# Transformer block: neighborhood attention, gated linear attention, gated feed-forward layer

A Trainium2 kernel in Tile, and a series of changes to it. Each change is traced through the code, then its result is given.

The kernel projects normalised tokens into attention and gated-linear-attention inputs kept in DRAM, runs both branches, merges them through `w_out`, and ends with a gated feed-forward layer. In the printed matmuls each fp32 operand is split into a high and a low F32R part, by `hi_lo` or, for `yh` and `yl`, in line, and three PE matmuls per step accumulate in PSUM. The gate and up products use seven half-size block products, P1 to P7: `sums` builds left-hand combinations in `stg`, `put` writes split pages of these and of plain blocks into tag "y" of `yp` (its opening is left out; it is taken to have just the eight slots that `yt` fills), and the right-hand blocks stand in `bp` and `tpl`. Work of the first group starts inside the `w_out` scope, where its raw pages lie in `wop`. Tile derives the waits for data from tile accesses, and a slot or a closed pool's bytes pass on only after all accessors of the earlier tile are done.

## The inputs

The reference program's inputs, by name, type and shape:

~~~text
x: float32 [1, 1024, 1024]
c: float32 [1, 1024]
ctx: float32 [1, 256, 1024]
c_ctx: float32 [1024]
w_mod: float32 [1, 1024, 6144]
b_mod: float32 [1, 6144]
norm1_g: float32 [1, 1024]
norm2_g: float32 [1, 1024]
w_in: float32 [1, 1024, 5152]
na_q_norm_g: float32 [1, 64]
na_k_norm_g: float32 [1, 64]
na_rpb: float32 [1, 8, 15, 31]
gla_w_alpha: float32 [1, 2, 16, 256]
gla_b_alpha: float32 [1, 2, 256]
gla_norm_g: float32 [1, 128]
w_branch_na: float32 [1, 512, 1024]
w_branch_gla: float32 [1, 512, 1024]
w_out: float32 [1, 1024, 1024]
w_ffn_gate: float32 [1, 1024, 2816]
w_ffn_up: float32 [1, 1024, 2816]
w_ffn_down: float32 [1, 2816, 1024]
~~~

## The kernel

This version passes the check below. Parts that the changes do not touch are left out, as marked.

~~~python
from contextlib import ExitStack
import numpy as np
import concourse.bass as bass
import concourse.tile as tile
from concourse import mybir
from concourse.masks import make_identity
from concourse._compat import with_exitstack
F32 = mybir.dt.float32
F32R = mybir.dt.float32r
AF = mybir.ActivationFunctionType
ALU = mybir.AluOpType
AX = mybir.AxisListType
PSUM = bass.MemoryType.PSUM
DRAM = bass.MemoryType.DRAM
P = 128
D = 1024
T = 1024
TC = 256
KT = D // P
NT = T // P
NTC = TC // P
ROWS = 16
GW = 64
NAH = 8
GH = 4
DFF = 2816
EPS = 1e-6
HD = 2
NPB = 3
NPH = 2
NPREP = 1
NORM_ACT = 1
NF = lambda i: i and i % 3 == 0
GATE = (None,) * 10
F0 = 3
FS = (2, 2, 2, 4)
FP = (3, 3, 2, 0)
FO = (2, 2, 2, 2)
BIG = 1e30
NKEEP = 14
NX = 2
NX2 = 8
NRW = 3
NA = 5
NTAIL = (2, 4)
@with_exitstack
def hybrid_block_kernel(
# ... lines 48 to 65 left out
    w_gla: bass.AP,
    w_out: bass.AP,
    w_gate: bass.AP,
    w_up: bass.AP,
# ... lines 70 to 77 left out
):
    nc = tc.nc
    PE, ACT, DVE, POOL, SP = nc.tensor, nc.scalar, nc.vector, nc.gpsimd, nc.sync
    dram = ctx.enter_context(tc.tile_pool(name="dram", bufs=1, space=DRAM))
    q_d = dram.tile([T, D], F32, name="q_d")
    k_d = dram.tile([T, D], F32, name="k_d")
    v_d = dram.tile([T, 512], F32, name="v_d")
    kc_d = dram.tile([TC, D], F32, name="kc_d")
    vc_d = dram.tile([TC, 512], F32, name="vc_d")
    gqk_d = dram.tile([T, D], F32, name="gqk_d")
    gv_d = dram.tile([T, 512], F32, name="gv_d")
    gkc_d = dram.tile([TC, 512], F32, name="gkc_d")
    gvc_d = dram.tile([TC, 512], F32, name="gvc_d")
    og_d = dram.tile([512, T], F32, name="og_d")
    ma_d = dram.tile([D, T], F32, name="ma_d")
    mb_d = dram.tile([D, T], F32, name="mb_d")
    ona_d = dram.tile([512, T], F32, name="ona_d")
    ogl_d = dram.tile([512, T], F32, name="ogl_d")
    x2_d = dram.tile([T, D], F32, name="x2_d")
    z_d = dram.tile([64, T + TC], F32, name="z_d")
    mod_d = dram.tile([4, D], F32, name="mod_d")
    a_d = dram.tile([DFF, T], F32, name="a_d")
    const = ctx.enter_context(tc.tile_pool(name="const", bufs=1))
    rawp = ctx.enter_context(tc.tile_pool(name="rawp", bufs=3))
    small = ctx.enter_context(tc.tile_pool(name="small", bufs=3))
    stg = ctx.enter_context(tc.tile_pool(name="stg", bufs=3))
    def pool(name, bufs=1, side="left", space=None):
        kw = {"space": space} if space is not None else {}
        return tc.tile_pool(name=name, bufs=bufs, side=side, reuse_waits="tile", **kw)
    def page(name, dt=F32, cols=512, tag="st"):
        return stg.tile([P, cols], dt, tag=tag, name=name)
    ident = const.tile([P, P], F32, name="ident")
    make_identity(nc, ident)
    ones = const.tile([P, 2], F32, name="ones")
    DVE.memset(ones, 1.0)
    nhalf = const.tile([P, 16], F32, name="nhalf")
    DVE.memset(nhalf, -0.5)
    cs_in = const.tile([P, KT, 2], F32, name="cs_in")
    SP.dma_start(cs_in, cT)
    sel_sb = const.tile([P, 2], F32, name="sel_sb")
    SP.dma_start(sel_sb, sel)
    n1_sb = const.tile([P, KT], F32, name="n1_sb")
    SP.dma_start(n1_sb, n1)
    n2_sb = const.tile([P, KT], F32, name="n2_sb")
    bcol = const.tile([P, 16], F32, name="bcol")
    SP.dma_start(bcol, b_col)
    qg_sb = const.tile([P, 1], F32, name="qg_sb")
    kg_sb = const.tile([P, 1], F32, name="kg_sb")
    qgn = const.tile([P, 1], F32, name="qgn")
    cs = const.tile([P, KT, 32], F32, name="cs")
    DVE.memset(cs, 0.0)
    cth = const.tile([P, KT, 2], F32, name="cth")
# ... lines 130 to 134 left out
    def hi_lo(hi, lo, src, lo_eng=None, after=None):
        c = ACT.copy(hi, src)
        if after is not None:
            tc.add_manual_dep(c.ins, marks[after].ins.name, sched, reason="order")
        (lo_eng or DVE).tensor_tensor(lo, src, hi.bitcast(F32), op=ALU.subtract)
    def load_page(pl, src, k0, per, ncols, tag, scale_row=None, lo_eng=None, after=None):
        raw = rawp.tile([P, per, ncols], F32, tag="raw", name="raw")
        SP.dma_start(raw, src[k0 * P:(k0 + per) * P, :].rearrange("(k p) n -> p k n", p=P))
        if scale_row is not None:
            POOL.tensor_tensor(raw, raw, scale_row.unsqueeze(1).broadcast_to([P, per, ncols]), op=ALU.mult)
        hi = pl.tile([P, per, ncols], F32R, tag=tag, name="w_hi")
        lo = pl.tile([P, per, ncols], F32R, tag=tag, name="w_lo")
        hi_lo(hi, lo, raw, lo_eng, after)
        return hi, lo
    def load_w(pl, src, nk, ncols, tag="w", **kw):
        per = 1024 // ncols
        pages = [load_page(pl, src, k0, per, ncols, tag, **kw) for k0 in range(0, nk, per)]
        return (lambda k: pages[k // per][0][:, k % per, :]), (lambda k: pages[k // per][1][:, k % per, :])
    def cut(w, s):
        return (lambda k: w[0](k)[:, s]), (lambda k: w[1](k)[:, s])
    def mm3(ps, ks, st, mv, first=True, last=True):
        sh, sl = st
        vh, vl = mv
        ks = list(ks)
        for k in ks:
            PE.matmul(ps, sh(k), vh(k), start=first and k == ks[0], stop=False)
            PE.matmul(ps, sh(k), vl(k), start=False, stop=False)
            PE.matmul(ps, sl(k), vh(k), start=False, stop=last and k == ks[-1])
    def rms_scale(ss, n):
        w = ss.shape[1]
        r = small.tile([P, w], F32, tag=f"r{w}", name="r")
        DVE.tensor_scalar(r, ss, 1.0 / n, EPS, op0=ALU.mult, op1=ALU.add)
        POOL.tensor_tensor(r, r, nhalf[:, 0:w], op=ALU.pow)
        return r
    s1 = ExitStack()
    hp = s1.enter_context(pool("hp"))
    wp = s1.enter_context(pool("wp", 8))
    hh = hp.tile([P, KT, T], F32R, name="hh")
    hl = hp.tile([P, KT, T], F32R, name="hl")
    with ExitStack() as sa:
        hcp = sa.enter_context(pool("hcp"))
        hch = hcp.tile([P, KT, TC], F32R, name="hch")
        hcl = hcp.tile([P, KT, TC], F32R, name="hcl")
        jps = sa.enter_context(pool("jps", 4, space=PSUM))
        def h_tok(t):
            if t < NT:
                s = slice(t * P, (t + 1) * P)
                return (lambda k: hh[:, k, s]), (lambda k: hl[:, k, s])
            s = slice((t - NT) * P, (t - NT + 1) * P)
            return (lambda k: hch[:, k, s]), (lambda k: hcl[:, k, s])
        NPRE = 4
        pre = []
        with ExitStack() as ss_:
            xp = ss_.enter_context(pool("xp"))
# ... lines 189 to 192 left out
            def load_wm(kt):
                wm = wmp.tile([P, KT, 2, P], F32, tag="wm", name="wm")
                for s in range(2):
                    SP.dma_start(wm[:, :, s, :], w_view[:, :, s, kt * P:(kt + 1) * P])
                return wm
            def load_x(t):
                xt = xp.tile([P, D], F32, name=f"xt{t}")
                src = x[t * P:(t + 1) * P, :] if t < NT else xc[(t - NT) * P:(t - NT + 1) * P, :]
                SP.dma_start(xt, src)
                junk = rawp.tile([P, D], F32, tag="raw", name="junk")
                ssq = small.tile([P, 1], F32, tag="ssq", name="ssq")
                ACT.activation(junk, xt, AF.Square, accum_out=ssq)
                r = rms_scale(ssq, D)
                DVE.tensor_scalar_mul(xt, xt, r)
                xs.append(xt)
# ... lines 208 to 214 left out
            bs1 = hcp.tile([P, KT], F32, name="bs1")
            DVE.tensor_scalar_add(bs1, bcol[:, 8:16], 1.0)
            ab = hcp.tile([P, KT, 2, 2], F32, name="ab")
            qpages = []
            for kt in range(KT):
# ... lines 220 to 224 left out
                mp = tps.tile([P, 2, P], F32, tag="mp", name="mp")
# ... lines 226 to 229 left out
                mr = wmp.tile([P, 2, P], F32, tag="mr", name="mr")
                DVE.tensor_copy(mr, mp)
                mc = tps.tile([P, 2, 2], F32, tag="mp", name="mc")
# ... lines 233 to 237 left out
                for i in range(2):
                    s = slice(i * 512, (i + 1) * 512)
                    tx = tps.tile([P, 512], F32, tag="tx", name="tx", bufs=2)
# ... lines 241 to 246 left out
                for t in range(NPRE):
                    if kt == 0:
                        pre.append(jps.tile([P, 512], F32, tag="j", name="psj"))
# ... lines 250 to 252 left out
            for kt in range(KT):
                tcx = tps.tile([P, 512], F32, tag="tx", name="tcx", bufs=2)
# ... lines 255 to 262 left out
        cos_sb = jp.tile([P, NT, 64], F32, name="cos_sb", bufs=1)
        SP.dma_start(cos_sb, cos_t)
        sin_sb = jp.tile([P, NT, 32], F32, name="sin_sb", bufs=1)
        SP.dma_start(sin_sb, sin_t)
        def store_rows(dst, t, src):
            if t < NT:
                for r2 in range(2):
                    r = 2 * t + r2
                    SP.dma_start(
                        dst.rearrange("(c r j) f -> r c j f", c=8, r=ROWS)[r],
                        src[r2 * GW:(r2 + 1) * GW])
            else:
                SP.dma_start(dst[(t - NT) * P:(t - NT + 1) * P, :], src)
        def norm_heads(ps, dst, t):
            sq = jp.tile([P, 512], F32, tag="sq", name="sq")
            ACT.activation(sq, ps, AF.Square)
            ssq = small.tile([P, NAH], F32, tag="ssq8", name="ssq8")
            DVE.tensor_reduce(ssq, sq.rearrange("p (h d) -> p h d", h=NAH), axis=AX.X, op=ALU.add)
            r = rms_scale(ssq, 64)
            st = jp.tile([P, NAH, 2, 64], F32, tag="st", name="st")
            DVE.tensor_tensor(st[:, :, 0, :], ps.rearrange("p (h d) -> p h d", h=NAH),
                              r.unsqueeze(2).broadcast_to([P, NAH, 64]), op=ALU.mult)
            ACT.copy(st[:, :, 1, :], st[:, :, 0, :])
            store_rows(dst, t, st.rearrange("p h u d -> p (h u d)"))
        bt = jp.tile([P, 4, 256], F32, name="bt", bufs=1)
# ... lines 288 to 291 left out
        def mod_units():
            for s in range(4):
                mp = mps.tile([P, 256], F32, tag="mp", name="mp2")
                for k in range(KT):
                    wm = jp.tile([P, D], F32, tag="wm", name="wm2", bufs=3)
# ... lines 297 to 300 left out
                    if k == KT - 1:
                        mr = jp.tile([P, 256], F32, tag="mr", name="mr2", bufs=1)
# ... lines 303 to 308 left out
        for job, c0 in (("q", 0), ("k", 512), ("v", 1024), ("gqk", 1536), ("gv", 2048)):
# ... lines 310 to 313 left out
            for t in range(NT if job == "q" else NT + NTC):
# ... lines 315 to 320 left out
                else:
                    nj += 1
                    ps = (jps, jpb)[nj % 2].tile([P, 512], F32, tag="j", name="psj")
# ... lines 324 to 328 left out
                elif job == "v":
                    sv = jp.tile([P, 512], F32, tag="sq", name="sv")
                    ACT.copy(sv, ps)
                    store_rows(v_d if t < NT else vc_d, t, sv)
                elif job == "gv":
                    sv = jp.tile([P, 512], F32, tag="sq", name="sgv")
# ... lines 335 to 339 left out
                elif half:
                    st = jp.tile([P, 4, 2, 64], F32, tag="st", name="stc")
# ... lines 342 to 346 left out
                else:
                    t1 = jp.tile([P, 8, 64], F32, tag="sq", name="t1")
                    DVE.tensor_tensor(t1, ps.rearrange("p (h d) -> p h d", h=8),
                                      cos_sb[:, t].unsqueeze(1).broadcast_to([P, 8, 64]), op=ALU.mult)
                    t2 = jp.tile([P, 8, 2, 2, 16], F32, tag="t2", name="t2")
# ... lines 352 to 357 left out
                    st = jp.tile([P, 8, 2, 64], F32, tag="st", name="str")
# ... lines 359 to 362 left out
        wz_raw = jp.tile([P, KT, 32], F32, name="wz_raw", bufs=1)
        SP.dma_start(wz_raw, w_in[:, 3072:3104].rearrange("(k p) n -> p k n", p=P))
        wz = jp.tile([P, KT, 64], F32R, name="wz", bufs=1)
        hi_lo(wz[:, :, 0:32], wz[:, :, 32:64], wz_raw)
        for a, b, n, i0, o in ((hh, hl, 512, 0, 0), (hh, hl, 512, 512, 512), (hch, hcl, 256, 0, 1024)):
            ps = jps.tile([P, 512], F32, tag="j", name="psz")
# ... lines 369 to 371 left out
            sz = jp.tile([P, 512], F32, tag="sq", name="sz")
# ... lines 373 to 376 left out
    def dense_units():
        for ch in range(10):
# ... lines 379 to 381 left out
            for m in range(2):
                for hf in range(2):
                    ts_ = slice(hf * 512, (hf + 1) * 512)
                    ps = mm.tile([P, 512], F32, tag="mm", name="psd")
# ... lines 386 to 394 left out
    def fill(n):
        for _ in range(n):
            next(units, None)
    with ExitStack() as sn:
        npl = sn.enter_context(pool("npl", side="right"))
        nps = sn.enter_context(pool("nps", space=PSUM))
        nmask = npl.tile([P, 5, P], F32, name="nmask")
        SP.dma_start(nmask, na_mask)
        vds = {}
        def na_prepare(h):
            qd = npl.tile([P, 8, P], F32, tag="qd", name="qd")
            SP.dma_start(qd, q_d[:, h * P:(h + 1) * P].rearrange("(c p) f -> p c f", p=P))
            kd = npl.tile([P, 10, P], F32, tag="kd", name="kd")
            SP.dma_start(kd[:, 0:8], k_d[:, h * P:(h + 1) * P].rearrange("(c p) f -> p c f", p=P))
            SP.dma_start(kd[:, 8:10], kc_d[:, h * P:(h + 1) * P].rearrange("(c p) f -> p c f", p=P))
            if h % 2 == 0:
                vd = vds[h] = npl.tile([P, 10, P], F32, tag="vd", name="vd")
                SP.dma_start(vd[:, 0:8], v_d[:, h * 64:h * 64 + P].rearrange("(c p) f -> p c f", p=P))
                SP.dma_start(vd[:, 8:10], vc_d[:, h * 64:h * 64 + P].rearrange("(c p) f -> p c f", p=P))
            bias = npl.tile([P, 5, P], F32, tag="bias", name="bias")
# ... lines 415 to 419 left out
            vhl = npl.tile([P, 10, 2, 64], F32R, tag="vhl", name="vhl", bufs=2)
            hi_lo(vhl[:, :, 0, :], vhl[:, :, 1, :], vd[:, :, po:po + 64], POOL)
            qh = npl.tile([P, T], F32R, tag="qh", name="qh", bufs=2)
            ql = npl.tile([P, T], F32R, tag="ql", name="ql", bufs=2)
            ks = npl.tile([P, T + TC], F32R, tag="ks", name="ks", bufs=2)
            for i in range(2):
                tp = nps.tile([P, 512], F32, tag="T", name="tpq", bufs=2)
# ... lines 427 to 431 left out
            for i in range(3):
                n = 4 if i < 2 else 2
                tp = nps.tile([P, 512], F32, tag="T", name="tpk", bufs=2)
# ... lines 435 to 443 left out
        for h in range(NAH):
            bias, vhl, qh, ql, ks = nxt
            po = 64 * (h % 2)
            if h % 2 == 0:
                oT = npl.tile([P, T], F32, tag="oT", name="oT")
            for c2 in range(4):
                cp = nps.tile([P, 2, TC], F32, tag="C", name="cp")
# ... lines 451 to 454 left out
                mn = small.tile([P, 2], F32, tag="mn", name="mn")
                DVE.tensor_reduce(mn, cp, axis=AX.X, op=ALU.min)
                mx = small.tile([P, 2], F32, tag="mx", name="mx")
                sums = small.tile([P, 2, 2], F32, tag="sums", name="sums")
                blocks, pbs, ns = [], [], []
                for ci in range(2):
# ... lines 461 to 464 left out
                    lp = nps.tile([P, 512], F32, tag="L", name="lp", bufs=2)
# ... lines 466 to 468 left out
                    pb = npl.tile([P, 640], F32, tag="pb", name="pb", bufs=NPB)
# ... lines 470 to 479 left out
                rs = small.tile([P, 2], F32, tag="rs", name="rs")
# ... lines 481 to 487 left out
                pv = nps.tile([P, 2, 2, P], F32, tag="pv", name="pv")
                for g0 in range(0, len(blocks), 4):
                    grp = blocks[g0:g0 + 4]
                    nb = len(grp)
                    pt = nps.tile([P, 4, P], F32, tag="T", name="pt", bufs=2)
                    for u, (ci, j, kt) in enumerate(grp):
                        PE.transpose(pt[:, u], pbs[ci][:, j * P:(j + 1) * P], ident)
                    phl = npl.tile([P, 2, 4, P], F32R, tag="phl", name="phl", bufs=NPH)
# ... lines 496 to 499 left out
                t1 = npl.tile([P, 2, P], F32, tag="t1", name="t1n")
                marks[h * 4 + c2] = ACT.copy(t1, pv[:, :, 1, :])
                t2 = npl.tile([P, 2, P], F32, tag="t2", name="t2n")
# ... lines 503 to 515 left out
    zT = gp.tile([64, T + TC], F32, name="zT")
    SP.dma_start(zT, z_d)
    mF = gp.tile([P, P], F32, name="mF")
    SP.dma_start(mF, mask_f)
    mB = gp.tile([P, P], F32, name="mB")
    SP.dma_start(mB, mask_b)
    rst = gp.tile([P, T], F32, name="rst")
# ... lines 523 to 525 left out
    ba = gp.tile([P, GH], F32, name="ba")
    SP.dma_start(ba, b_alpha)
    gg = gp.tile([P, 1], F32, name="gg")
    SP.dma_start(gg, gla_g)
    ggh = gp.tile([P, 1], F32, name="ggh")
    DVE.tensor_scalar_mul(ggh, gg, 0.5)
    w2 = gp.tile([64, GH, P], F32, name="w2")
# ... lines 533 to 537 left out
    def gla_prepare(h):
        gq = gp.tile([P, NT, P], F32, tag="gq", name="gq")
        SP.dma_start(gq, gqk_d[:, h * P:(h + 1) * P].rearrange("(c p) f -> p c f", p=P))
        gk = gp.tile([P, NT + NTC, P], F32, tag="gk", name="gk")
        SP.dma_start(gk[:, 0:NT], gqk_d[:, 512 + h * P:512 + (h + 1) * P].rearrange("(c p) f -> p c f", p=P))
        SP.dma_start(gk[:, NT:], gkc_d[:, h * P:(h + 1) * P].rearrange("(c p) f -> p c f", p=P))
        la = gp.tile([P, T + TC], F32, tag="la", name="la")
        for o, n in ((0, 512), (512, 512), (1024, 256)):
            ps = gps.tile([P, 512], F32, tag="tr", name="psl")
# ... lines 547 to 551 left out
        cum = gp.tile([P, T + TC], F32, tag="cum", name="cum")
# ... lines 553 to 559 left out
        nl = small.tile([P, 1], F32, tag="nl", name="nl")
        DVE.tensor_scalar_mul(nl[0:64], cum[0:64, T + TC - 1:T + TC], -1.0)
        DVE.tensor_scalar_mul(nl[64:128], cum[64:128, T:T + 1], -1.0)
        ein = gp.tile([P, T + TC], F32, tag="la", name="ein")
        ACT.activation(ein[:, 0:T], cum[:, 0:T], AF.Exp)
        ACT.activation(ein[:, T:], cum[:, T:], AF.Exp, bias=nl)
        ex = gp.tile([P, T], F32, tag="ex", name="ex")
        ACT.activation(ex, cum[:, 0:T], AF.Exp, scale=-1.0)
        dec = small.tile([P, ROWS], F32, tag="dec", name="dec")
# ... lines 569 to 571 left out
        qT = gp.tile([P, T], F32, tag="qT", name="qT", bufs=2)
        kT = gp.tile([P, T], F32, tag="kT", name="kT", bufs=2)
        for i in range(2):
            s = slice(i * 512, (i + 1) * 512)
            tp = gps.tile([P, 512], F32, tag="tr", name="tq")
# ... lines 577 to 579 left out
            tp = gps.tile([P, 512], F32, tag="tr", name="tk")
# ... lines 581 to 583 left out
        ke = gp.tile([P, T + TC], F32, tag="cum", name="ke")
# ... lines 585 to 587 left out
        tp = gps.tile([P, 512], F32, tag="tr", name="tkc")
# ... lines 589 to 591 left out
        ket = gp.tile([P, NT + NTC, P], F32, tag="ket", name="ket", bufs=2)
        for i in (2, 0, 1):
            n = 4 if i < 2 else 2
            tp = gps.tile([P, 512], F32, tag="tr", name="tke")
# ... lines 596 to 599 left out
    def gla_states(h, qT, kT, ket, dec):
        gv = gp.tile([P, NT + NTC, P], F32, tag="gv", name="gv")
        SP.dma_start(gv[:, 0:NT], gv_d[:, h * P:(h + 1) * P].rearrange("(c p) f -> p c f", p=P))
        SP.dma_start(gv[:, NT:], gvc_d[:, h * P:(h + 1) * P].rearrange("(c p) f -> p c f", p=P))
        S = gp.tile([P, ROWS, P], F32, tag="S", name="S")
        pu = gps.tile([P, 4, P], F32, tag="u0", name="pu0")
# ... lines 606 to 609 left out
        for i in range(4):
            i8, odd = 8 * (i // 2), i % 2
            pu = gps.tile([P, 4, P], F32, tag=f"u{odd}", name="pu")
# ... lines 613 to 629 left out
    def gla_out(h, i, qT, kT, gv, S):
        ogt = page("ogt", tag="sb")
        SP.dma_start(ogt, og_d[h * P:(h + 1) * P, i * 512:(i + 1) * 512])
        af = gps.tile([P, 4, P], F32, tag="af", name="af")
        ab_ = gps.tile([P, 4, P], F32, tag="ab", name="ab_")
# ... lines 635 to 638 left out
        A = gp.tile([P, 4, P], F32, tag="A", name="A")
        A2 = gp.tile([P, 4, P], F32, tag="A2", name="A2")
# ... lines 641 to 643 left out
        po = gps.tile([P, 4, P], F32, tag="o", name="po")
# ... lines 645 to 652 left out
        sq = gp.tile([P, 4, P], F32, tag="A2", name="sqo")
# ... lines 654 to 656 left out
        pss = gps.tile([P, 4, 2], F32, tag="u1", name="pss")
# ... lines 658 to 660 left out
        pr = gps.tile([P, 4, P], F32, tag="af", name="pr")
# ... lines 662 to 668 left out
    for h in range(GH):
        cur = nxt
        if h == HD:
# ... lines 672 to 677 left out
            yt = [[yp.tile([P, 2, 512], F32, tag="y", name="y") for _ in range(4)] for _ in range(2)]
            y = lambda hf, f: yt[hf][f // 2][:, f % 2, :]
            def branch_units(o_d, w_d, gate_d, ps_pool, pl, first):
                w = [load_w(pl, w_d[:, c * 512:(c + 1) * 512], 4, 512, tag="wb") for c in range(2)]
                o = load_w(pl, o_d, 4, 1024, tag="o")
                for hf in range(2):
                    ts_ = slice(hf * 512, (hf + 1) * 512)
                    for f in range(KT):
                        ta = page("ta", tag="st")
                        SP.dma_start(ta, gate_d[f * P:(f + 1) * P, ts_])
                        ps = ps_pool.tile([P, 512], F32, tag="mm", name="psb")
                        m = f % 4
                        mm3(ps, range(4), cut(w[f // 4], slice(m * P, (m + 1) * P)), cut(o, ts_))
                        if first:
                            DVE.scalar_tensor_tensor(y(hf, f), ta, 1.0, ps, op0=ALU.add, op1=ALU.mult)
                        else:
                            DVE.scalar_tensor_tensor(ta, ta, 1.0, ps, op0=ALU.add, op1=ALU.mult)
                            DVE.tensor_tensor(y(hf, f), y(hf, f), ta, op=ALU.add)
                        yield
            units = branch_units(ona_d, w_na, ma_d, mm, d1p, True)
        gv, S = gla_states(h, *cur)
        fill(FS[h])
        if h + 1 < GH:
            nxt = gla_prepare(h + 1)
            fill(FP[h])
        if h == GH - 1:
            fill(100)
# ... lines 705 to 708 left out
        for i in range(2):
            gla_out(h, i, cur[0], cur[1], gv, S)
            if h < GH - 1:
                fill(FO[h])
    sg.close()
    fill(100)
# ... lines 715 to 717 left out
    B11, B21 = (bp.tile([P, 2, 4, 512], F32R, name=n) for n in ("B11", "B21"))
    a2 = bp.tile([P, KT, 1], F32, name="a2")
    b2 = bp.tile([P, KT, 1], F32, name="b2")
    h2s = ExitStack()
    h2p = h2s.enter_context(pool("h2p"))
    h2 = [[h2p.tile([P, 4, 512], F32, name=f"h2_{i}{j}") for j in range(2)] for i in range(2)]
    with nc.allow_non_contiguous_dma(reason="one column per feature tile"):
        SP.dma_start(b2[:, :, 0], mod_d[1].rearrange("(k p) -> p k", p=P))
        SP.dma_start(a2[:, :, 0], mod_d[2].rearrange("(k p) -> p k", p=P))
    DVE.scalar_tensor_tensor(a2[:, :, 0], a2[:, :, 0], 1.0, n2_sb, op0=ALU.add, op1=ALU.mult)
    xps = sd.enter_context(pool("xps", 2, side="right", space=PSUM))
    def lhs_pages(src, g, pl=rawp, bufs=3):
        raws = []
        for j in range(2):
            raw = pl.tile([P, 4, 256], F32, tag="raw", name="raw", bufs=bufs)
            SP.dma_start(raw, src[j * 512:(j + 1) * 512, g * 256:(g + 1) * 256].rearrange("(k p) n -> p k n", p=P))
            raws.append(raw)
        a11, a21 = raws[0][:, :, 0:P], raws[0][:, :, P:]
        a12, a22 = raws[1][:, :, 0:P], raws[1][:, :, P:]
        ops_ = {}
        def put(n, t):
            pg_ = yp.tile([P, 2, 4, P], F32R, tag="y", name="w_" + n)
            hi_lo(pg_[:, 0], pg_[:, 1], t, POOL)
            ops_[n] = pg_
        def sums():
            s1, s2, s3, s4 = (stg.tile([P, 4, P], F32, tag=tg, name="sc") for tg in ("st", "sb", "st", "sb"))
            DVE.tensor_tensor(s1, a21, a22, op=ALU.add)
            DVE.tensor_tensor(s2, s1, a11, op=ALU.subtract)
            DVE.tensor_tensor(s3, a11, a21, op=ALU.subtract)
            DVE.tensor_tensor(s4, a12, s2, op=ALU.subtract)
            return s1, s2, s3, s4
        return ops_, put, sums, (a11, a12, a22)
    rhs = {"P1": "B11", "P2": "B21", "P3": "B22", "P4": "T4", "P5": "T1", "P6": "T2", "P7": "T3"}
    tb = {"B11": B11, "B21": B21}
    def product(n, ops_, ps, first):
        w, b = ops_[n], tb[rhs[n]]
        for k in range(4):
            PE.matmul(ps, w[:, 0, k], b[:, 0, k], start=first and k == 0, stop=False, skip_group_check=True)
            PE.matmul(ps, w[:, 0, k], b[:, 1, k], start=False, stop=False, skip_group_check=True)
            PE.matmul(ps, w[:, 1, k], b[:, 0, k], start=False, stop=k == 3, skip_group_check=True)
    def puts(put, sc, a22, which=("P6", "P7", "P5", "P4", "P3")):
        s1, s2, s3, s4 = sc
        for n, t in (("P6", s2), ("P7", s3), ("P5", s1), ("P4", a22), ("P3", s4)):
            if n in which:
                put(n, t)
    def first_block(ops_):
        X = xps.tile([P, 512], F32, tag="X", name="fX")
        u2 = up0.tile([P, 512], F32, tag="u2", name="u2")
        product("P1", ops_, X, True)
        ACT.copy(u2, X)
        return X, u2
    with ExitStack() as so:
        wop = so.enter_context(pool("wop", 8, side="right"))
        ops = so.enter_context(pool("ops", space=PSUM))
        wos = []
        for c in range(2):
            g1b = page("g1b", tag="sb")
            SP.dma_start(g1b, mod_d[0:1, c * 512:(c + 1) * 512].broadcast_to([P, 512]))
            wos.append(load_w(wop, w_out[:, c * 512:(c + 1) * 512], KT, 512, tag=f"w{c}", scale_row=g1b))
        for t in range(NT):
            s = slice(t * P, (t + 1) * P)
            hf, s4 = t // 4, slice((t % 4) * P, (t % 4 + 1) * P)
            yh, yl = [], []
            for u in range(2):
                a = stg.tile([P, 4, P], F32R, tag="st", name="yh")
                b = stg.tile([P, 4, P], F32R, tag="sb", name="yl")
                for v in range(2):
                    src = yt[hf][2 * u + v][:, :, s4]
                    ACT.mul(a[:, 2 * v:2 * v + 2], src, 0.5)
                    DVE.scalar_tensor_tensor(b[:, 2 * v:2 * v + 2], src, 0.5,
                                             a[:, 2 * v:2 * v + 2].bitcast(F32), op0=ALU.mult, op1=ALU.subtract)
                yh.append(a)
                yl.append(b)
            xt = rawp.tile([P, D], F32, tag="raw", name="xt2")
            SP.dma_start(xt, x[s, :])
            tm = rawp.tile([P, D], F32, tag="raw", name="tm")
            for c in range(2):
                ps = mm.tile([P, 512], F32, tag="mm", name="pso")
                mm3(ps, range(KT), ((lambda k: yh[k // 4][:, k % 4, :]), (lambda k: yl[k // 4][:, k % 4, :])), wos[c])
                cs_ = slice(c * 512, (c + 1) * 512)
                DVE.tensor_tensor(xt[:, cs_], xt[:, cs_], ps, op=ALU.add)
            SP.dma_start(x2_d[s, :], xt)
            ssq = small.tile([P, 1], F32, tag="ssq", name="ssq2")
            ACT.activation(tm, xt, AF.Square, accum_out=ssq)
            r = rms_scale(ssq, D)
            DVE.tensor_scalar_mul(tm, xt, r)
            tp = ops.tile([P, KT, P], F32, tag="tp", name="tp2", bufs=2)
            for k in range(KT):
                PE.transpose(tp[:, k], tm[:, k * P:(k + 1) * P], ident)
            for kh in range(2):
                ks_ = slice(4 * kh, 4 * kh + 4)
                ht = h2[kh][hf][:, :, s4]
                DVE.tensor_tensor(ht, tp[:, ks_], a2[:, ks_].broadcast_to([P, 4, P]), op=ALU.mult)
                POOL.tensor_tensor(ht, ht, b2[:, ks_].broadcast_to([P, 4, P]), op=ALU.add)
                if hf == 0:
                    bt_ = (B11, B21)[kh]
                    hi_lo(bt_[:, 0, :, s4], bt_[:, 1, :, s4], ht)
            if hf == 1:
                (b11, b12), (b21, b22) = ((b[:, :, s4] for b in r2) for r2 in h2)
                DVE.tensor_tensor(b11, b12, b11, op=ALU.subtract)
                DVE.tensor_tensor(b12, b22, b12, op=ALU.subtract)
        first = []
        for src in (w_gate, w_up):
            ops_, put, sums, (a11, a12, a22) = lhs_pages(src, 0, wop, 4)
            put("P1", a11)
            put("P2", a12)
            X, u2 = first_block(ops_)
            product("P2", ops_, X, False)
            first.append([ops_, put, sums, a22, X, u2])
        for f in first:
            f[2] = f[2]()
            puts(f[1], f[2], f[3], ("P6", "P7", "P5", "P4", "P3") if f is first[0] else ("P4",))
# ... lines 830 to 833 left out
    for n in ("B22", "T2", "T3", "T1", "T4"):
        tb[n] = tpl.tile([P, 2, 4, 512], F32R, name=n)
    (b11, b12), (b21, b22) = h2
    def split(n, src):
        for q in range(4):
            s4 = slice(q * P, (q + 1) * P)
            hi_lo(tb[n][:, 0, :, s4], tb[n][:, 1, :, s4], src[:, :, s4])
    def comb(eng, dst, p_, q_, op):
        for q in range(4):
            s4 = slice(q * P, (q + 1) * P)
            eng.tensor_tensor(dst[:, :, s4], p_[:, :, s4], q_[:, :, s4], op=op)
    split("B22", b22)
    comb(DVE, b22, b22, b11, ALU.subtract)
    split("T2", b22)
    split("T3", b12)
    split("T1", b11)
    comb(POOL, b21, b21, b22, ALU.subtract)
    split("T4", b21)
    h2s.close()
    up = sf.enter_context(pool("up", 3))
    def blocks_of(src, g, done, pre=None):
        if pre is None:
            ops_, put, sums, (a11, a12, a22) = lhs_pages(src, g)
            put("P1", a11)
            put("P2", a12)
            puts(put, sums(), a22)
        else:
            ops_, put, sc, a22, X, u2 = pre
            if pre is first[1]:
                puts(put, sc, a22, ("P6", "P7", "P5", "P3"))
        if pre is None:
            X, u2 = first_block(ops_)
        Y, Z, W = (fps.tile([P, 512], F32, tag=n, name="f" + n) for n in "YZW")
        u3 = up.tile([P, 512], F32, tag="u3", name="u3")
        u6 = up.tile([P, 512], F32, tag="u6", name="u6")
        product("P6", ops_, Y, True)
        DVE.tensor_tensor(u2, u2, Y, op=ALU.add)
        if pre is None:
            product("P2", ops_, X, False)
        done(0, 0, X)
        product("P7", ops_, Z, True)
        DVE.tensor_tensor(u3, u2, Z, op=ALU.add)
        product("P5", ops_, W, True)
        DVE.tensor_tensor(u3, u3, W, op=ALU.add)
        done(1, 1, u3)
        product("P4", ops_, Z, False)
        DVE.tensor_tensor(u6, u2, Z, op=ALU.add)
        done(1, 0, u6)
        product("P3", ops_, W, False)
        DVE.tensor_tensor(u2, u2, W, op=ALU.add)
        done(0, 1, u2)
    for g in range(DFF // 256):
        gate = {}
        def gate_done(m, hf, src):
            t1 = up.tile([P, 512], F32, tag="t1", name="t1f", bufs=6)
            ACT.activation(t1, src, AF.Tanh, scale=0.5)
            DVE.scalar_tensor_tensor(t1, t1, 1.0, src, op0=ALU.add, op1=ALU.mult)
            gate[m, hf] = t1
        def up_done(m, hf, src):
            t1 = gate[m, hf]
            DVE.scalar_tensor_tensor(t1, t1, 0.5, src, op0=ALU.mult, op1=ALU.mult)
            r0 = g * 256 + m * P
            SP.dma_start(a_d[r0:r0 + P, hf * 512:(hf + 1) * 512], t1)
        blocks_of(w_gate, g, gate_done, first[0] if g == 0 else None)
        blocks_of(w_up, g, up_done, first[1] if g == 0 else None)
    sf.close()
    sd.close()
    NK = DFF // P
    with ExitStack() as sf:
        fp = sf.enter_context(pool("fp"))
        dps = sf.enter_context(pool("dps", 8, space=PSUM))
        kept = {}
        def wd_page(k):
            if k in kept:
                return kept[k]
            raw = rawp.tile([P, D], F32, tag="raw", name="raw")
            SP.dma_start(raw, w_down[k * P:(k + 1) * P, :])
            pg_ = fp.tile([P, 2, D], F32R, tag=f"wd{k}" if k < NKEEP else "wdx", name="wd", bufs=1 if k < NKEEP else NX)
            hi_lo(pg_[:, 0], pg_[:, 1], raw)
            if k < NKEEP:
                kept[k] = pg_
            return pg_
        g2b = fp.tile([P, D], F32, name="g2b")
        SP.dma_start(g2b, mod_d[3:4, :].broadcast_to([P, D]))
        for hf in range(2):
            ps = [dps.tile([P, 512], F32, tag="d", name="psdn") for _ in range(8)]
            def step(k):
                ar = page("ar")
                SP.dma_start(ar, a_d[k * P:(k + 1) * P, hf * 512:(hf + 1) * 512])
                a = fp.tile([P, 2, 512], F32R, tag="a", name="a", bufs=NA)
                hi_lo(a[:, 0], a[:, 1], ar)
                return a, wd_page(k)
            def go(i, k, a, w):
                c = slice((i % 2) * 512, (i % 2 + 1) * 512)
                s = slice((i // 2) * P, (i // 2 + 1) * P)
                PE.matmul(ps[i], a[:, 0, s], w[:, 0, c], start=k == 0, stop=False)
                PE.matmul(ps[i], a[:, 0, s], w[:, 1, c], start=False, stop=False)
                PE.matmul(ps[i], a[:, 1, s], w[:, 0, c], start=False, stop=k == NK - 1)
            ntail = NTAIL[hf]
            for k in range(NK - ntail):
                aw = step(k)
# ... lines 935 to 937 left out
            for i in range(8):
                for aw in aws:
                    go(i, *aw)
                s = slice(hf * 512 + (i // 2) * P, hf * 512 + (i // 2 + 1) * P)
                c = slice((i % 2) * 512, (i % 2 + 1) * 512)
                x2t = fp.tile([P, 512], F32, tag="x2", name="x2t", bufs=NX2)
                SP.dma_start(x2t, x2_d[s, c])
                ot = page("ot", tag="sb")
                DVE.tensor_tensor(ot, ps[i], g2b[:, c], op=ALU.mult)
                DVE.tensor_tensor(x2t, x2t, ot, op=ALU.add)
                SP.dma_start(out[s, c], x2t)
def _tables():
    n = 16
# ... lines 951 to 954 left out
    for a, pos in enumerate((t // GW, t % GW)):
        ang = pos.astype(np.float32)[:, None] * freqs.astype(np.float32)
        cos[:, 32 * a:32 * a + 16] = np.cos(ang)
        cos[:, 32 * a + 16:32 * a + 32] = np.cos(ang)
        sin[:, 16 * a:16 * a + 16] = np.sin(ang)
    cos = np.ascontiguousarray(cos.reshape(NT, P, 64).transpose(1, 0, 2))
    sin = np.ascontiguousarray(sin.reshape(NT, P, 32).transpose(1, 0, 2))
    j = np.arange(P)[:, None]
    i = np.arange(P)[None, :]
    same = (j // GW) == (i // GW)
    mf = (same & (j <= i)).astype(np.float32)
    mb = (same & (j >= i)).astype(np.float32)
    r, jq = np.arange(P)[:, None] // 8, np.arange(P)[:, None] % 8
    rk, jk = np.arange(P)[None, :] // 8, np.arange(P)[None, :] % 8
    rs = np.clip(r - 4, 0, ROWS - 8)
    row_ok = (rk >= rs) & (rk < rs + 8)
# ... lines 971 to 979 left out
def _arrange(i):
# ... lines 981 to 983 left out
    d = np.arange(3)
    ri = np.clip(r[None, None, :] - r[:, None, None] + 7, 0, 14)
    ci = 8 * (d[None, :, None] - 1) + jq[None, None, :] - jq[:, None, None] + 15
    ri = np.broadcast_to(ri, (P, 3, P))
    out = {
        "x": f["x"][0], "xc": f["ctx"][0],
        "cT": np.ascontiguousarray(np.stack([f["c"][0].reshape(KT, P), f["c_ctx"].reshape(KT, P)], 2).transpose(1, 0, 2)),
        "w_mod": f["w_mod"][0], "b_row": f["b_mod"], "b_col": col(f["b_mod"][0, :2 * D], 16),
        "n1": col(f["norm1_g"][0], KT), "n2": col(f["norm2_g"][0], KT), "w_in": f["w_in"][0],
        "qg": np.concatenate([f["na_q_norm_g"][0]] * 2)[:, None],
        "kg": np.concatenate([f["na_k_norm_g"][0]] * 2)[:, None],
        "rpb": np.ascontiguousarray(f["na_rpb"][0][:, ri, ci]),
# ... lines 996 to 1003 left out
def kernel(**inputs):
# ... lines 1005 to 1010 left out
    for name, a in _arrange(inputs).items():
        a = np.ascontiguousarray(a)
        arrays[f"in_{name}_dram"] = a
        args.append(nc.dram_tensor(f"in_{name}_dram", a.shape, _mybir.dt.from_np(a.dtype), kind="ExternalInput").ap())
    args.append(nc.dram_tensor("out_0_dram", (T, D), _mybir.dt.float32, kind="ExternalOutput").ap())
# ... lines 1016 to 1020 left out
~~~

## The check

Each version is built for the chip and then run in the instruction-level simulator with its race detector on. The run must end, and the outputs must be finite and agree with the reference within bounds. A version can fail by a data race (a PSUM bank conflict among them), a semaphore race, a deadlock, NaN or inf, wrong values, a read of memory that it has not written, or a refusal by the build. The simulator fills memory that was never written with NaN and refuses most reads of bytes that still belong to an earlier tile. Tile gives a tile its slot at its first write; tiles of one tag take their slots in the order in which the code first writes them, while other ready work may be reordered; a deadlock over slots is found when the kernel is built.

## Change 1, to the kernel above

~~~diff
--- before.py
+++ after.py
@@ -860,7 +860,7 @@
         else:
             ops_, put, sc, a22, X, u2 = pre
             if pre is first[1]:
-                puts(put, sc, a22, ("P6", "P7", "P5", "P3"))
+                puts(put, sc, a22)
         if pre is None:
             X, u2 = first_block(ops_)
         Y, Z, W = (fps.tile([P, 512], F32, tag=n, name="f" + n) for n in "YZW")
~~~

In blocks_of, the w_up block of the first group now calls puts with its default list, so P4 is put again along with P6, P7, P5 and P3. Two things are to be checked: whether the bytes behind a22 still belong to its raw page when that put reads them, and whether the tag "y" slots of yp can hold or release both P4 pages in write order.

`a22` is `raws[1][:, :, P:]`, half of a page that `lhs_pages(src, 0, wop, 4)` took from `wop`. The added put in `blocks_of` becomes that page's last reader, so the page owns its bytes until then. `wop` held 16 weight pages and 4 raw pages of 4 KiB, 80 KiB. `tpl`, opened afterwards on the same side, takes 5 x 16 KiB for `B22`, `T2`, `T3`, `T1` and `T4`, and must wait for the page.

Tag "y" has the eight slots that `yt` filled. The `w_gate` P6, P7, P5, P4 and P3 pages hold five until their products, which read the `tpl` tiles, P6 with `T2` first. The first `w_up` P4 page has lost its reader to the new `ops_["P4"]` and leaves. `w_up` P6, P7 and P5 make eight.

The second P4 waits for a `w_gate` page, the products for `tpl`, `tpl` for the `a22` page, and that page for the second P4. Behind this circle the puts of `g` = 1 queue, its pages fill the three `rawp` slots, and its fourth page load waits as well.

Verdict: it deadlocks.

Result: the version deadlocked.

~~~text
DeadlockException: Deadlock detected!
Tile raw_9328 (needed by I-9329, InstDMACopy from kernel.py::733) is waiting for a slot of tag 'raw' (without tag= or offset=, a tile's tag is its name) of pool 'rawp' (bufs=3); all of that tag's slots are held by raw_9184, raw_9186, raw_9326.
Tile w_P4_9100 (needed by I-9101, InstTensorCopy from kernel.py::136) is waiting for a slot of tag 'y' of pool 'yp' (bufs=8); all of that tag's slots are held by w_P3_8929, w_P4_8926, w_P5_8923, w_P5_9097, w_P6_8917, w_P6_9091, w_P7_8920, w_P7_9094.
If the tiles on a line above must be live at the same time, raise bufs= for their tag or give some of them another tag.
  line 1016, in kernel: with _tile.TileContext(nc) as tc:
~~~

## Change 2, to the kernel above

~~~diff
--- before.py
+++ after.py
@@ -826,7 +826,8 @@
             first.append([ops_, put, sums, a22, X, u2])
         for f in first:
             f[2] = f[2]()
-            puts(f[1], f[2], f[3], ("P6", "P7", "P5", "P4", "P3") if f is first[0] else ("P4",))
+            if f is first[0]:
+                puts(f[1], f[2], f[3])
     sm.close()
     sf = ExitStack()
     tpl = sf.enter_context(pool("tpl", side="right"))
@@ -860,7 +861,7 @@
         else:
             ops_, put, sc, a22, X, u2 = pre
             if pre is first[1]:
-                puts(put, sc, a22, ("P6", "P7", "P5", "P3"))
+                puts(put, sc, a22)
         if pre is None:
             X, u2 = first_block(ops_)
         Y, Z, W = (fps.tile([P, 512], F32, tag=n, name="f" + n) for n in "YZW")
~~~

The loop over first now calls puts only for the w_gate entry, and blocks_of puts all five operands of the w_up entry, P4 included. Two things are to be checked: whether the s1 to s4 tiles of w_up keep their stg slots until blocks_of reads them, and whether a22 of w_up still owns its bytes in wop at its put in blocks_of.

`sums` of each entry writes two "st" and two "sb" tiles, and `stg` has three slots per tag. The second `w_up` tile of each tag takes a slot that the `w_gate` puts have released, since `puts(f[1], f[2], f[3])` still runs for `first[0]`. The four `w_up` tiles then stay until their puts in `blocks_of` read them, so this place holds.

`a22` of `w_up` lies in a `wop` raw page, and its only P4 put now stands in `blocks_of`. The page owns its bytes until that put. `tpl` opens on the same side with 5 x 16 KiB, the size of `wop` at 16 + 4 pages of 4 KiB, so its tiles wait for the page.

Of the eight "y" slots, the `w_gate` P6, P7, P5, P4 and P3 pages hold five until products with the `tpl` tiles, starting with `T2`. `w_up` P6, P7 and P5 fill the rest. P4 waits for a `w_gate` page, its product for `tpl`, `tpl` for the `a22` page, the page for P4. The `g` = 1 loads then jam the three `rawp` slots behind it.

Verdict: it deadlocks.

Result: the version deadlocked.

~~~text
DeadlockException: Deadlock detected!
Tile raw_9325 (needed by I-9326, InstDMACopy from kernel.py::733) is waiting for a slot of tag 'raw' (without tag= or offset=, a tile's tag is its name) of pool 'rawp' (bufs=3); all of that tag's slots are held by raw_9181, raw_9183, raw_9323.
Tile w_P4_9097 (needed by I-9098, InstTensorCopy from kernel.py::136) is waiting for a slot of tag 'y' of pool 'yp' (bufs=8); all of that tag's slots are held by w_P3_8929, w_P4_8926, w_P5_8923, w_P5_9094, w_P6_8917, w_P6_9088, w_P7_8920, w_P7_9091.
If the tiles on a line above must be live at the same time, raise bufs= for their tag or give some of them another tag.
  line 1017, in kernel: with _tile.TileContext(nc) as tc:
~~~

## Change 3, to the kernel above

~~~diff
--- before.py
+++ after.py
@@ -37,10 +37,8 @@
 FP = (3, 3, 2, 0)
 FO = (2, 2, 2, 2)
 BIG = 1e30
-NKEEP = 14
+NKEEP = 15
 NX = 2
-NX2 = 8
-NRW = 3
 NA = 5
 NTAIL = (2, 4)
 @with_exitstack
@@ -141,7 +139,7 @@
         raw = rawp.tile([P, per, ncols], F32, tag="raw", name="raw")
         SP.dma_start(raw, src[k0 * P:(k0 + per) * P, :].rearrange("(k p) n -> p k n", p=P))
         if scale_row is not None:
-            POOL.tensor_tensor(raw, raw, scale_row.unsqueeze(1).broadcast_to([P, per, ncols]), op=ALU.mult)
+            POOL.tensor_tensor(raw[:, 0, :], raw[:, 0, :], scale_row, op=ALU.mult)
         hi = pl.tile([P, per, ncols], F32R, tag=tag, name="w_hi")
         lo = pl.tile([P, per, ncols], F32R, tag=tag, name="w_lo")
         hi_lo(hi, lo, raw, lo_eng, after)
@@ -726,10 +724,10 @@
         SP.dma_start(a2[:, :, 0], mod_d[2].rearrange("(k p) -> p k", p=P))
     DVE.scalar_tensor_tensor(a2[:, :, 0], a2[:, :, 0], 1.0, n2_sb, op0=ALU.add, op1=ALU.mult)
     xps = sd.enter_context(pool("xps", 2, side="right", space=PSUM))
-    def lhs_pages(src, g, pl=rawp, bufs=3):
+    def lhs_pages(src, g):
         raws = []
         for j in range(2):
-            raw = pl.tile([P, 4, 256], F32, tag="raw", name="raw", bufs=bufs)
+            raw = rawp.tile([P, 4, 256], F32, tag="raw", name="raw")
             SP.dma_start(raw, src[j * 512:(j + 1) * 512, g * 256:(g + 1) * 256].rearrange("(k p) n -> p k n", p=P))
             raws.append(raw)
         a11, a21 = raws[0][:, :, 0:P], raws[0][:, :, P:]
@@ -755,11 +753,6 @@
             PE.matmul(ps, w[:, 0, k], b[:, 0, k], start=first and k == 0, stop=False, skip_group_check=True)
             PE.matmul(ps, w[:, 0, k], b[:, 1, k], start=False, stop=False, skip_group_check=True)
             PE.matmul(ps, w[:, 1, k], b[:, 0, k], start=False, stop=k == 3, skip_group_check=True)
-    def puts(put, sc, a22, which=("P6", "P7", "P5", "P4", "P3")):
-        s1, s2, s3, s4 = sc
-        for n, t in (("P6", s2), ("P7", s3), ("P5", s1), ("P4", a22), ("P3", s4)):
-            if n in which:
-                put(n, t)
     def first_block(ops_):
         X = xps.tile([P, 512], F32, tag="X", name="fX")
         u2 = up0.tile([P, 512], F32, tag="u2", name="u2")
@@ -769,11 +762,9 @@
     with ExitStack() as so:
         wop = so.enter_context(pool("wop", 8, side="right"))
         ops = so.enter_context(pool("ops", space=PSUM))
-        wos = []
-        for c in range(2):
-            g1b = page("g1b", tag="sb")
-            SP.dma_start(g1b, mod_d[0:1, c * 512:(c + 1) * 512].broadcast_to([P, 512]))
-            wos.append(load_w(wop, w_out[:, c * 512:(c + 1) * 512], KT, 512, tag=f"w{c}", scale_row=g1b))
+        g1b = wop.tile([P, D], F32, name="g1b", bufs=1)
+        SP.dma_start(g1b, mod_d[0:1, :].broadcast_to([P, D]))
+        wos = [load_w(wop, w_out[:, hf * 512:(hf + 1) * 512], KT, 512, tag=f"w{hf}") for hf in range(2)]
         for t in range(NT):
             s = slice(t * P, (t + 1) * P)
             hf, s4 = t // 4, slice((t % 4) * P, (t % 4 + 1) * P)
@@ -795,7 +786,8 @@
                 ps = mm.tile([P, 512], F32, tag="mm", name="pso")
                 mm3(ps, range(KT), ((lambda k: yh[k // 4][:, k % 4, :]), (lambda k: yl[k // 4][:, k % 4, :])), wos[c])
                 cs_ = slice(c * 512, (c + 1) * 512)
-                DVE.tensor_tensor(xt[:, cs_], xt[:, cs_], ps, op=ALU.add)
+                DVE.tensor_tensor(tm[:, cs_], ps, g1b[:, cs_], op=ALU.mult)
+                DVE.tensor_tensor(xt[:, cs_], xt[:, cs_], tm[:, cs_], op=ALU.add)
             SP.dma_start(x2_d[s, :], xt)
             ssq = small.tile([P, 1], F32, tag="ssq", name="ssq2")
             ACT.activation(tm, xt, AF.Square, accum_out=ssq)
@@ -818,15 +810,12 @@
                 DVE.tensor_tensor(b12, b22, b12, op=ALU.subtract)
         first = []
         for src in (w_gate, w_up):
-            ops_, put, sums, (a11, a12, a22) = lhs_pages(src, 0, wop, 4)
+            ops_, put, sums, (a11, a12, a22) = lhs_pages(src, 0)
             put("P1", a11)
             put("P2", a12)
             X, u2 = first_block(ops_)
             product("P2", ops_, X, False)
-            first.append([ops_, put, sums, a22, X, u2])
-        for f in first:
-            f[2] = f[2]()
-            puts(f[1], f[2], f[3], ("P6", "P7", "P5", "P4", "P3") if f is first[0] else ("P4",))
+            first.append((ops_, put, sums(), a22, X, u2))
     sm.close()
     sf = ExitStack()
     tpl = sf.enter_context(pool("tpl", side="right"))
@@ -855,12 +844,16 @@
         if pre is None:
             ops_, put, sums, (a11, a12, a22) = lhs_pages(src, g)
             put("P1", a11)
+            s1, s2, s3, s4 = sums()
+        else:
+            ops_, put, (s1, s2, s3, s4), a22, X, u2 = pre
+        put("P6", s2)
+        if pre is None:
             put("P2", a12)
-            puts(put, sums(), a22)
-        else:
-            ops_, put, sc, a22, X, u2 = pre
-            if pre is first[1]:
-                puts(put, sc, a22, ("P6", "P7", "P5", "P3"))
+        put("P7", s3)
+        put("P5", s1)
+        put("P4", a22)
+        put("P3", s4)
         if pre is None:
             X, u2 = first_block(ops_)
         Y, Z, W = (fps.tile([P, 512], F32, tag=n, name="f" + n) for n in "YZW")
@@ -940,7 +933,7 @@
                     go(i, *aw)
                 s = slice(hf * 512 + (i // 2) * P, hf * 512 + (i // 2 + 1) * P)
                 c = slice((i % 2) * 512, (i % 2 + 1) * 512)
-                x2t = fp.tile([P, 512], F32, tag="x2", name="x2t", bufs=NX2)
+                x2t = fp.tile([P, 512], F32, tag="x2", name="x2t", bufs=4)
                 SP.dma_start(x2t, x2_d[s, c])
                 ot = page("ot", tag="sb")
                 DVE.tensor_tensor(ot, ps[i], g2b[:, c], op=ALU.mult)
~~~

This change applies g1b after the w_out matmul, takes the first lhs_pages from rawp, defers all puts but P1 and P2 to blocks_of, and sets NKEEP to 15 with four x2 buffers. Two things are to be checked: whether the rawp and stg slots serve both first entries without deadlock until their puts, and whether each w_out product column is scaled by g1b exactly once.

Four pages share three `rawp` slots, so `w_up` page 1 needs the slot of `w_gate` page 0. That page is read by `put("P1", a11)` and by s1, s2 and s3 of the `w_gate` sums, none of which touches `w_up`. The two `sums()` calls need four "st" and four "sb" tiles in three slots each. The fourth ones follow the `w_gate` puts of P6, P7 and P5, which are "y" tiles five to seven of eight and read no `w_up` sum. The late `w_up` P4 put holds a `rawp` page, nothing in `wop`, so `tpl` gets its bytes and the `w_gate` products free "y" slots.

`load_w` gets no `scale_row` for `w_out`, so its pages stay unscaled. `DVE.tensor_tensor(tm[:, cs_], ps, g1b[:, cs_], op=ALU.mult)` scales the finished eight-step sum, and `c` = 0 and 1 cover columns 0 to 1023 once each before the add into `xt`.

In `fp`, 15 x 8 + 2 x 8 + 5 x 4 + 4 x 2 + 4 KiB is 168 KiB, the same as with 14 kept pages and eight "x2" buffers.

Verdict: it passes the check.

Result: the version passed the check.

## Change 4, to the kernel above

~~~diff
--- before.py
+++ after.py
@@ -818,7 +818,7 @@
                 DVE.tensor_tensor(b12, b22, b12, op=ALU.subtract)
         first = []
         for src in (w_gate, w_up):
-            ops_, put, sums, (a11, a12, a22) = lhs_pages(src, 0, wop, 4)
+            ops_, put, sums, (a11, a12, a22) = lhs_pages(src, 0, wop)
             put("P1", a11)
             put("P2", a12)
             X, u2 = first_block(ops_)
~~~

The first-group call of lhs_pages drops its argument 4, so the tag "raw" in wop has three slots for the four pages of w_gate and w_up. Two things are to be checked: whether the first w_gate page can be released by its sums without waiting on the second w_up page, and whether both a22 views keep their bytes until put("P4", a22) has read them.

The fourth page, `w_up` page 1, needs the slot of `w_gate` page 0. That page is read by `put("P1", a11)` and by s1, s2 and s3 of the `w_gate` `sums`. Those sums also read `w_gate` page 1, take `stg` slots freed by `yh` and `yl`, and need no "y" slot. `put` hands its subtraction to POOL and `first_block` copies with ACT, so no `w_up` work stands before the sums on DVE. Page 0 is released without `w_up` page 1, and the load follows.

Four pages over three slots reuse just that one slot, so `w_gate` page 1 keeps its bytes through P2, s1, s4 and P4. `w_up` page 1 has no successor in the tag. Its P4 put runs in the second turn of `for f in first`, and `blocks_of` does not read `a22` for `first[1]`.

That put is the tenth "y" tile. With eight slots, `w_gate` P3 and `w_up` P4 take slots of P1 and P2 pages, whose products need only `B11` and `B21` from the `t` loop. `wop` therefore empties and `tpl` gets its bytes.

Verdict: it passes the check.

Result: the version passed the check.

## Change 5, to the kernel above

~~~diff
--- before.py
+++ after.py
@@ -141,7 +141,7 @@
         raw = rawp.tile([P, per, ncols], F32, tag="raw", name="raw")
         SP.dma_start(raw, src[k0 * P:(k0 + per) * P, :].rearrange("(k p) n -> p k n", p=P))
         if scale_row is not None:
-            POOL.tensor_tensor(raw, raw, scale_row.unsqueeze(1).broadcast_to([P, per, ncols]), op=ALU.mult)
+            POOL.tensor_tensor(raw[:, 0, :], raw[:, 0, :], scale_row, op=ALU.mult)
         hi = pl.tile([P, per, ncols], F32R, tag=tag, name="w_hi")
         lo = pl.tile([P, per, ncols], F32R, tag=tag, name="w_lo")
         hi_lo(hi, lo, raw, lo_eng, after)
~~~

In load_page, the multiplication by scale_row now covers only raw[:, 0, :] instead of the whole raw page with a broadcast row. Two things are to be checked: whether every one of the per row groups of a w_out page carries the g1b factor when hi_lo reads raw, and whether g1b keeps its stg slot until the last load_page of its column half has read it.

`load_w` computes `per = 1024 // ncols`, and for `w_out` `ncols` is 512, so each raw page is [128, 2, 512] and holds two row groups. The DMA writes both groups, and `hi_lo(hi, lo, raw, lo_eng, after)` reads both. The POOL multiplication between them now touches only `raw[:, 0, :]`. With `KT` = 8 there are four pages per column half: row groups 0, 2, 4 and 6 carry `g1b`, while 1, 3, 5 and 7 go to PE unscaled.

`g1b` is a "sb" page of `stg`, which has three slots, and the two column halves take two. Its readers are the four POOL multiplications of its half, and the slot is released after all of them, so this place holds.

`mm3` sums all eight groups into `ps`, and `DVE.tensor_tensor(xt[:, cs_], xt[:, cs_], ps, op=ALU.add)` adds that with no further factor. The row `mod_d[0:1]` is a computed modulation, so four of eight partial sums enter `xt` without the gate they need. Every value is written and finite, but `x2_d` and the feed-forward input built from `xt` are wrong.

Verdict: it gives wrong values.

Result: the version gave wrong values.

~~~text
output 0 (1, 1024, 1024): relative error 2.158e+00 (under 2e-2 is asked for); farthest at (0, 125, 277): -58.374122619628906 for 68.6392822265625
~~~
